# A change to a kernel

A Trainium2 kernel in raw Bass. Each change is traced through the code before it is run; then its result is given, and at the end why.

## The inputs

From the reference program:

~~~python
D_MODEL = 1024
BATCH = 1
SEQ = 1024
DEPTH = 1
PLE_DIM = 256
N_HEADS = 16
N_KV_HEADS = 2
HEAD_DIM = 64
GROUP = N_HEADS // N_KV_HEADS
ATTN_WIDTH = N_HEADS * HEAD_DIM
KV_WIDTH = N_KV_HEADS * HEAD_DIM
CONV_WIDTH = D_MODEL
CONV_KERNEL = 31
WINDOW = 128
BLOCK = 128
ROPE_DIM = HEAD_DIM // 4
ROPE_THETA = 500000.0
N_BRANCH = 2
EPS = 1e-6
MAX_POS_OFFSET = 1024
COL_SIZES = (CONV_WIDTH, CONV_WIDTH, CONV_WIDTH,
             ATTN_WIDTH, KV_WIDTH, KV_WIDTH, ATTN_WIDTH,
             D_MODEL, D_MODEL)
IN_WIDTH = sum(COL_SIZES)
kernel_name = "hybrid_conformer_conv_swa_sink_gated_merge"
_drawn_inputs = setup_inputs
def setup_inputs(seed: int = 0) -> dict:
    key = jax.random.key(seed)
    ks = jax.random.split(key, 20)
    f32 = jnp.float32
    x = jax.random.normal(ks[0], (BATCH, SEQ, D_MODEL), f32)
    p = jax.random.normal(ks[1], (DEPTH, BATCH, SEQ, PLE_DIM), f32)
    offsets = jax.random.randint(ks[2], (BATCH, 1), 0, MAX_POS_OFFSET, dtype=jnp.int32)
    positions = offsets + jnp.arange(SEQ, dtype=jnp.int32)[None, :]
    w_in = jax.random.normal(ks[3], (DEPTH, D_MODEL, IN_WIDTH), f32) * D_MODEL ** -0.5
    ln_pre = 1.0 + 0.05 * jax.random.normal(ks[4], (DEPTH, D_MODEL), f32)
    ln_post = 1.0 + 0.05 * jax.random.normal(ks[5], (DEPTH, D_MODEL), f32)
    w_dw = jax.random.normal(ks[6], (DEPTH, CONV_KERNEL, CONV_WIDTH), f32) * CONV_KERNEL ** -0.5
    b_dw = 0.02 * jax.random.normal(ks[7], (DEPTH, CONV_WIDTH), f32)
    conv_ln_g = 1.0 + 0.05 * jax.random.normal(ks[8], (DEPTH, CONV_WIDTH), f32)
    conv_ln_b = 0.02 * jax.random.normal(ks[9], (DEPTH, CONV_WIDTH), f32)
    w_pw = jax.random.normal(ks[10], (DEPTH, CONV_WIDTH, CONV_WIDTH), f32) * CONV_WIDTH ** -0.5
    sinks = 0.5 * jax.random.normal(ks[11], (DEPTH, N_HEADS), f32)
    w_br_conv = jax.random.normal(ks[12], (DEPTH, CONV_WIDTH, D_MODEL), f32) * CONV_WIDTH ** -0.5
    w_br_attn = jax.random.normal(ks[13], (DEPTH, ATTN_WIDTH, D_MODEL), f32) * ATTN_WIDTH ** -0.5
    w_out = jax.random.normal(ks[14], (DEPTH, D_MODEL, D_MODEL), f32) * D_MODEL ** -0.5
    w_ple_gate = jax.random.normal(ks[15], (DEPTH, D_MODEL, D_MODEL), f32) * D_MODEL ** -0.5
    w_ple_proj = jax.random.normal(ks[16], (DEPTH, PLE_DIM, D_MODEL), f32) * PLE_DIM ** -0.5
    return {"x": x, "p": p, "positions": positions, "w_in": w_in, "ln_pre": ln_pre,
            "ln_post": ln_post, "w_dw": w_dw, "b_dw": b_dw, "conv_ln_g": conv_ln_g,
            "conv_ln_b": conv_ln_b, "w_pw": w_pw, "sinks": sinks, "w_br_conv": w_br_conv,
            "w_br_attn": w_br_attn, "w_out": w_out, "w_ple_gate": w_ple_gate,
            "w_ple_proj": w_ple_proj}
def setup_inputs(seed=0):
    import zlib
    import numpy as np
    out = dict(_drawn_inputs(seed))
    spreads = {}
    factors = {'conv_ln_b': 4.323, 'sinks': 8.0}
    for name, (base, spread) in spreads.items():
        noise = np.random.default_rng([zlib.crc32(name.encode()), seed]).standard_normal(out[name].shape)
        drawn = base * np.exp(spread * noise) if base else spread * noise
        out[name] = __import__('jax').numpy.asarray(drawn.astype(out[name].dtype))
    for name, factor in factors.items():
        out[name] = (out[name] * factor).astype(out[name].dtype)
    return out
~~~

## The kernel

This version passes the check below. Parts that the changes do not touch are left out, as marked.

~~~python
from contextlib import ExitStack
import concourse.bass as bass
from concourse import mybir
F32 = mybir.dt.float32
F32R = mybir.dt.float32r
I32 = mybir.dt.int32
U32 = mybir.dt.uint32
ALU = mybir.AluOpType
ACT = mybir.ActivationFunctionType
AX_X = mybir.AxisListType.X
P = 128
D = 1024
S = 1024
KT = D // P
HALF = 512
PLE_KT = 2
TAPS = 31
PAD = TAPS - 1
# ... lines 19 to 24 stand in the diff
LAST_PARTS = (slice(0, 128), slice(128, 512), slice(512, 768), slice(768, 1024))
NEG = -3.0e38
MAGIC = 12582912.0
TWO_PI = (6.28125, 0.0019350051879882812, 3.0199159819567e-07)
A0 = 0
K_TILE, V_TILE = 32, 33
Q0 = 34
C0 = 42
D0 = 50
# ... lines 34 to 49 left out
def build(nc, dram):
    with ExitStack() as ctx:
        def sem(name):
            return ctx.enter_context(nc.semaphore(name))
        KB = 1024
        start = (nc.sbuf_base + 31) // 32 * 32
        RA, RB, RC, RD, RE = (start + 32 * KB * j for j in range(5))
        W = start + 160 * KB
        G = W + 24 * KB
        def at(name, shape, dt, offset):
            return nc.alloc_sbuf_tensor_at(name, [P] + shape, dt, offset=offset)
# ... lines 61 to 64 left out
        qo = at("qo", [KT, S], F32, RD)
# ... lines 66 to 68 left out
        p_lo = at("p_lo", [PLE_KT, S], F32R, RD + 16 * KB)
        u_size = (4 * (PAD + S) + 31) // 32 * 32
        u = [at(f"u{j}", [PAD + S], F32, RD + 32 * KB - u_size * (2 - j)) for j in range(2)]
        wp_raw = at("wp_raw", [PLE_STEPS, KT * P], F32, RE)
        wp_hi = at("wp_hi", [PLE_STEPS, KT * P], F32R, RE + 8 * KB)
        wp_lo = at("wp_lo", [PLE_STEPS, KT * P], F32R, RE + 16 * KB)
        kdup = at("kdup", [2, S], F32, RE)
        vmix = at("vmix", [NB, P], F32, RE + 8 * KB)
        cos_t = at("cos_t", [S], F32, RE + 12 * KB)
        sin_t = at("sin_t", [S], F32, RE + 16 * KB)
        rtmp = at("rtmp", [S], F32, RE + 20 * KB)
        v_t = at("v_t", [S], F32, RE + 24 * KB)
        k_raw = at("k_raw", [S], F32, RE + 28 * KB)
        probs = [at(f"probs{g}", [HEADS // 2, P], F32, RE + KB * (24, 28)[g]) for g in range(2)]
# ... lines 83 to 88 stand in the diff
        merged = at("merged", [KT, S], F32, RA)
        c_hi = at("c_hi", [KT, S], F32R, RB)
        c_lo = at("c_lo", [KT, S], F32R, RC)
        y_hi = at("y_hi", [KT, S], F32R, RE)
# ... lines 93 to 96 left out
        x1_hi = at("x1_hi", [KT, S], F32R, RE)
# ... lines 98 to 101 left out
        w_hi = at("w_hi", [2, KT * P], F32R, W + 8 * KB)
        w_lo = at("w_lo", [2, KT * P], F32R, W + 16 * KB)
        tanh_t = at("tanh_t", [S], F32, G)
# ... lines 105 to 107 left out
        ring = at("ring", [2, S], F32, G + 4 * KB)
# ... lines 109 to 111 left out
        ident = at("ident", [P], F32, G + 20 * KB)
# ... lines 113 to 127 left out
        psg = ctx.enter_context(nc.psum_tensor("psg", [P, 2, S], F32))
        psb = ctx.enter_context(nc.psum_tensor("psb", [P, 4, HALF], F32))
# ... lines 130 to 145 left out
        ps_free = [sem("ps_free0"), sem("ps_free1")]
# ... lines 147 to 149 left out
        tanh_ready = sem("tanh_ready")
# ... lines 151 to 170 left out
        conv_done = sem("conv_done")
        csum_done = sem("csum_done")
        x_again = [sem(f"x_again{n}") for n in range(4)]
        ple_loaded = sem("ple_loaded")
# ... lines 175 to 180 stand in the diff
        unpacked = [sem(f"unpacked{n}") for n in range(2)]
        last_roped = sem("last_roped")
        rope_done = sem("rope_done")
        k_dup = sem("k_dup")
# ... lines 185 to 192 left out
        turned = sem("turned")
        pt_masked = sem("pt_masked")
        pt_copied = sem("pt_copied")
        pv_done = sem("pv_done")
        o_ready = sem("o_ready")
# ... lines 198 to 201 left out
        stored = sem("stored")
        XT, XR, PT, WALL, COLS, CONST, POS, SINKS, OUT = (dram[n] for n in (
            "xT", "x_rows", "pT", "weights", "cols", "masks", "positions", "sinks_b", "outT"))
        GATES, PLE = dram["gates"], dram["ple"]
# ... lines 206 to 213 stand in the diff
            return cols[:, k + COL[name]:k + COL[name] + 1]
        class Chain:
            def __init__(self, eng, s):
                self.eng, self.s, self.base, self.n = eng, s, 0, 0
            def step(self, ins):
# ... lines 219 to 222 left out
            def enter(self, i, per, first=0):
                self.before, self.per = self.base + self.n, per
                self.base, self.n = (i - first) * per + self.before, 0
# ... lines 226 to 232 left out
        def ple_freed(t):
            slot = ple_slot(t)
# ... lines 235 to 244 left out
        def _(sp):
            def load_weights(step, slot, need=None):
                if need is not None:
                    sp.wait_ge(w_lo_ready, need)
                sp.dma_start(w_raw[:, slot, :], WALL[:, step, :]).then_inc(w_loaded[slot], 16)
# ... lines 250 to 253 left out
            sp.dma_start(p_raw[:, 0, 0:HALF], PT[:, 0, 0:HALF]).then_inc(p_loaded[0], 16)
            sp.dma_start(p_raw[:, 0, HALF:], PT[:, 0, HALF:]).then_inc(p_loaded[1], 16)
            sp.dma_start(wp_raw[:, 0, FIRST:], WALL[:, 0, FIRST:]).then_inc(wp_loaded[0], 16)
            sp.dma_start(p_raw[:, 1, :], PT[:, 1, :]).then_inc(p_loaded[2], 16)
            for c in range(NB):
                if c == 2:
                    sp.dma_start(wp_raw[:, 1, :], WALL[:, 1, :]).then_inc(wp_loaded[1], 16)
                if c == 4:
                    sp.dma_start(ident[:], CONST[:, 0, :]).then_inc(ident_loaded, 16)
# ... lines 263 to 280 left out
            def pack(j):
                n, c = pack_of(j)
                sp.wait_ge(ps_free[j % 2], (Q0 + j) // 2 + 5)
                for par in range(2):
                    sp.dma_start(packs[n][32 * c + 16 * par:32 * c + 16 * par + ROT, :],
                                 qo[par * HD:par * HD + ROT, j, :]).then_inc(packed[n], 16)
            def unpack(n):
                sp.wait_ge(rope_done, n + 1)
                for j in range(3 * n, 3 * n + 3):
                    c = pack_of(j)[1]
                    for par in range(2):
                        sp.dma_start(qo[par * HD:par * HD + ROT, j, :],
                                     packs[n][32 * c + 16 * par:32 * c + 16 * par + ROT, :]).then_inc(unpacked[n], 16)
            sp.wait_ge(ps_free[0], K_TILE // 2 + 5)
            for g in range(2):
                for half in range(2):
                    sp.dma_start(kdup[half * HD + ROT:(half + 1) * HD, g, :],
                                 k_raw[g * HD + ROT:(g + 1) * HD, :]).then_inc(k_dup, 16)
# ... lines 299 to 301 left out
            for g in range(2):
                sp.dma_start(packs[0][ROT * g:ROT * g + ROT, :], k_raw[g * HD:g * HD + ROT, :]).then_inc(packed[0], 16)
# ... lines 304 to 307 left out
            for g in range(2):
                for half in range(2):
                    sp.dma_start(kdup[half * HD:half * HD + ROT, g, :], packs[0][ROT * g:ROT * g + ROT, :]).then_inc(k_dup, 16)
# ... lines 311 to 333 left out
        def _(pe):
            def product(slot, rhs_hi, rhs_lo, ready=None, kts=KT, wslot=0, wk=0, halves=(0, 1), beside=None):
                for k in range(kts):
# ... lines 337 to 341 left out
                    for n, (w, r) in enumerate(passes):
                        for h in halves:
                            mm = nc.tensor.matmul(psg[:, slot, h * HALF:(h + 1) * HALF],
# ... lines 345 to 348 left out
            def first_pair():
                order = [(slot, k) for k in range(KT - 3) for slot in range(2)]
                order += [(slot, k) for slot in range(2) for k in range(KT - 3, KT)]
                for slot, k in order:
# ... lines 353 to 357 left out
                    for n, (w, r) in enumerate(((w_hi, h_hi), (w_lo, h_hi), (w_hi, h_lo))):
                        if slot == 0 and n == 2:
                            pe.wait_ge(lo_ready, k + 1)
                        for h in range(2):
                            mm = nc.tensor.matmul(psg[:, slot, h * HALF:(h + 1) * HALF], w[:, slot, k * P:(k + 1) * P],
# ... lines 363 to 374 left out
            def late_pair(first, rhs_hi, rhs_lo, ready, half):
# ... lines 376 to 378 left out
                for slot, k in order:
# ... lines 380 to 384 left out
                    for n, (w, r) in enumerate(((w_hi, rhs_hi), (w_lo, rhs_hi), (w_hi, rhs_lo))):
                        mm = nc.tensor.matmul(psg[:, slot, cols_h], w[:, slot, k * P:(k + 1) * P], r[:, k, cols_h],
# ... lines 387 to 399 left out
            def mean_square(ready, count, blocks=range(NB), bank=2):
                pe.wait_ge(ready, count)
                for c in blocks:
                    mm = nc.tensor.matmul(psb[:, bank, c:c + 1], sums[:, c * P:(c + 1) * P], ones[:, 0:1],
                                          start=True, stop=True)
                mm.then_inc(msq_done, 1)
            def broadcast(n, banks=(0, 1), source=diag, first=0):
                pe.wait_ge(diag_ready, n)
                dg = source[:].rearrange("p c q -> p (c q)")
                for h, bank in enumerate(banks, first):
                    mm = nc.tensor.matmul(psb[:, bank, :], ones[:], dg[:, h * HALF:(h + 1) * HALF], start=True, stop=True)
                mm.then_inc(bcast_done, 1)
            def ple_pass(t, k, n, h):
                slot = ple_slot(t)
# ... lines 414 to 416 left out
                mm = nc.tensor.matmul(out, w[:, t // 4, cols_k], r[:, k, h * HALF:(h + 1) * HALF],
                                      start=(k == 0 and n == 0), stop=(k == PLE_KT - 1 and n == 2))
                if (k, n, h) == (PLE_KT - 1, 2, 1):
                    mm.then_inc(tile_done, 1)
# ... lines 421 to 461 left out
            def turn_values(k):
# ... lines 463 to 465 left out
                for c in range(NB):
                    mm = nc.tensor.transpose(psb[:, 2 + c // 4, (c % 4) * P:(c % 4 + 1) * P], v_t[:, c * P:(c + 1) * P], ident[:])
                mm.then_inc(v_turned, 1)
# ... lines 469 to 471 left out
            def scores(p, jp):
# ... lines 473 to 478 left out
                if p == 1 and jp == 0:
                    pe.wait_ge(last_roped, 2)
                if p == 3 and jp == 0:
                    pe.wait_ge(last_roped, 3)
                if p == 9 and jp == 0:
                    pe.wait_ge(last_roped, 4)
                if p == 13 and jp == 0:
                    pe.wait_ge(last_roped, 5)
                if i == 0:
                    pe.wait_ge(v_ready, 4)
                if 1 <= p <= 2:
                    pe.wait_ge(prev_used, i - 1)
# ... lines 491 to 502 stand in the diff
                                                  kdup[rows, g, keys:keys + width], start=True, stop=True)
                mm.then_inc(scores_done, 1)
# ... lines 505 to 538 stand in the diff
                n, h = divmod(p, 2)
                t = C0 + n
                half = slice(h * HALF, (h + 1) * HALF)
                scores(p, 0)
# ... lines 543 to 570 stand in the diff
                pe.wait_ge(csum_done, KT + 1)
# ... lines 572 to 580 stand in the diff
            pairs(D0 + 2, D0 + 6, h_hi, h_lo)
            tile(D0 // 2 + 3, 0, h_hi, h_lo, beside=lambda k: mean_square(var_summed, KT + 1) if k == 1 else None)
            tile(D0 // 2 + 3, 1, h_hi, h_lo, beside=lambda k: broadcast(3, source=diag_ln) if k == 1 else None)
            pairs(E0, F0, o_hi, o_lo, KT)
            pairs(F0, G0, c_hi, c_lo, 2 * KT)
# ... lines 586 to 595 left out
        def _(pool):
# ... lines 597 to 612 left out
            nc.gpsimd.tensor_scalar(cos_t[:], cos_t[:], -2.0, 1.0, ALU.mult, ALU.add).then_inc(trig_ready, 1)
            nc.gpsimd.tensor_scalar(sin_t[:], sin_t[:], cols[:, COL_SGN:COL_SGN + 1], None, ALU.mult).then_inc(trig_ready, 1)
# ... lines 615 to 620 left out
        def _(act):
            def settled():
                act.nop(nofuse=True)
            def high(a2, j):
                act.wait_ge(w_loaded[j % 2], (a2 + j // 2) * 16 + 16)
                act.wait_ge(tile_done, a2 * 2 + (j + KT - 1))
                nc.scalar.activation(w_hi[:, j % 2, :], w_raw[:, j % 2, :], ACT.Copy).then_inc(w_hi_ready, 1)
            def product_done(a2, j):
                act.wait_ge(tile_done, a2 * 2 + (j + KT + 1))
            def read_out(a2, j):
                act.wait_ge(ps_free[j], a2 + 5)
            def split_high(dst, k, src, scale=1.0):
                settled()
                nc.scalar.activation(dst[:, k, :], src, ACT.Copy, scale=scale).then_inc(hi_ready, 1)
            def spill(dst, slot):
                act.dma_start(dst, ring[:, slot, :]).then_inc(spilled[slot], 16)
            act.wait_ge(w_first_loaded, 16)
            nc.scalar.activation(wp_hi[:, 0, 0:FIRST], wp_raw[:, 0, 0:FIRST], ACT.Copy).then_inc(w_first_hi, 1)
            for n, (k, part) in enumerate(P_PARTS):
                if n == 2:
                    act.wait_ge(wp_loaded[0], 16)
                    nc.scalar.activation(wp_hi[:, 0, FIRST:], wp_raw[:, 0, FIRST:], ACT.Copy).then_inc(w_hi_ready, 1)
                act.wait_ge(p_loaded[min(n, 2)], 16)
                nc.scalar.activation(p_hi[:, k, part], p_raw[:, k, part], ACT.Copy).then_inc(p_hi_ready, 1)
            def read_ple(t):
                slot = ple_slot(t)
                src = psb[:, 2:4, :].rearrange("p b s -> p (b s)") if slot is None else psg[:, slot, :]
                act.wait_ge(tile_done, t + 1)
                nc.scalar.activation(ple_out[:, t, :], src, ACT.Copy).then_inc(ple_freed(t), PLE_FREES[t])
# ... lines 650 to 653 left out
            def first_high(j):
                act.wait_ge(w_loaded[j], 16)
                nc.scalar.activation(w_hi[:, j, :], w_raw[:, j, :], ACT.Copy).then_inc(w_hi_ready, 1)
# ... lines 657 to 662 left out
            nc.scalar.activation(wp_hi[:, 1, :], wp_raw[:, 1, :], ACT.Copy).then_inc(w_hi_ready, 1)
# ... lines 664 to 674 left out
            def glu_and_merge(i, first=False):
# ... lines 676 to 678 left out
                nc.scalar.activation(tanh_t[:], psg[:, 0, :], ACT.Tanh, scale=0.5).then_inc(ps_free[0], 1)
# ... lines 680 to 684 left out
                nc.scalar.activation(ring[:, 0, :], psg[:, 0, :], ACT.Tanh, scale=0.5).then_inc(ps_free[0], 1)
# ... lines 686 to 691 left out
                nc.scalar.activation(ring[:, 1, :], psg[:, 1, :], ACT.Tanh, scale=0.5).then_inc(ps_free[1], 1)
# ... lines 693 to 698 left out
            nc.scalar.activation(v_t[:], cos_t[:], ACT.Sin, scale=0.5).then_inc(sin_ready, 1)
# ... lines 700 to 702 left out
            nc.scalar.activation(k_raw[:], psg[:, 0, :], ACT.Copy).then_inc(ps_free[0], 1)
# ... lines 704 to 706 left out
            nc.scalar.activation(v_t[:], psg[:, 1, :], ACT.Copy).then_inc(ps_free[1], 1)
            def query_pair(i, conv_over=False):
                for j in range(2):
# ... lines 710 to 714 left out
                    nc.scalar.activation(qo[:, i * 2 + j, :], psg[:, j, :], ACT.Copy).then_inc(ps_free[j], 1)
# ... lines 716 to 718 left out
            upper_half, lower_half = slice(0, HD), slice(HD, P)
            nc.scalar.activation(vmix[upper_half], turned_values[upper_half], ACT.Copy).then_inc(v_ready, 1)
            nc.scalar.activation(vmix[lower_half, 1:], turned_values[lower_half, 0:NB - 1], ACT.Copy).then_inc(v_ready, 1)
            nc.scalar.activation(vmix[lower_half, 0, :], turned_values[lower_half, 0, :], ACT.Copy).then_inc(v_ready, 1)
            query_pair(1)
            query_pair(2, True)
            nc.scalar.activation(v_last[lower_half], turned_values[lower_half, NB - 1, :], ACT.Copy).then_inc(v_ready, 1)
            query_pair(KT // 2 - 1)
# ... lines 727 to 733 stand in the diff
                if p > 1:
                    act.wait_ge(turned, p - 1)
                for h in range(8):
                    head = slice(8 * g + h, 8 * g + h + 1)
                    src = probs[g][:, h, :] if p < 2 else score_banks(h // 4)[:, h % 4, P:]
                    ex = nc.scalar.activation(probs[g][:, h, :], src, ACT.Exp, bias=nmax[:, head], scale=SCALE,
                                              accum_out=denom[:, head])
                    if p > 1 and h % 4 == 3:
                        ex.then_inc(scores_read, 1)
                g8 = slice(8 * g, 8 * g + 8)
                nc.scalar.activation(esink[:, g8], esink[:, g8], ACT.Exp).then_inc(exp_done, 1)
# ... lines 745 to 766 stand in the diff
                if h == 1:
                    high((C0 + n) // 2, n % 2 + 2)
            for p in range(2 * NB):
                if p > 0:
                    gate_half(p - 1)
                if p == 0:
                    high(C0 // 2, 1)
# ... lines 774 to 790 left out
            def square_conv(c):
# ... lines 792 to 794 left out
                nc.scalar.activation(ring[:, c % 2, :], conv[:, c, :], ACT.Square).then_inc(sq_made, 1)
            for m in range(KT):
# ... lines 797 to 799 left out
                nc.scalar.activation(tanh_t[:], psg[:, j, :], ACT.Tanh, scale=0.5).then_inc(tanh_ready, 1)
# ... lines 801 to 806 left out
            def load_gate(r, slot, a2):
                act.wait_ge(ps_free[slot], a2 + 4)
                act.dma_start(ring[:, slot, :], GATES[:, r, :]).then_inc(gate_loaded[slot], 16)
            def norm_tanh(k):
# ... lines 811 to 813 left out
                nc.scalar.activation((tanh_t, work)[k % 2][:], conv[:, k, :], ACT.Tanh, bias=half_b[:, k:k + 1],
                                     scale=half_g[:, k:k + 1]).then_inc(ln_tanh, 1)
# ... lines 816 to 847 left out
            def x_back(h, k):
                act.dma_start(x_ring[:, k % 4, :], XT[:, k, h * HALF:(h + 1) * HALF]).then_inc(x_again[k % 4], 16)
            for k in range(4):
                x_back(0, k)
            def w_out_tile(a2, j, m, h):
                half = slice(h * HALF, (h + 1) * HALF)
# ... lines 854 to 857 left out
                nc.scalar.activation(square[:], psg[:, j, half], ACT.Square).then_inc(ps_free[j], 1)
                high(a2, j + 2)
            def x1_high(h, k):
                half = slice(h * HALF, (h + 1) * HALF)
                act.wait_ge(full_ready, (3 + h) * KT + k + 1)
                nc.scalar.activation(x1_hi[:, k, half], wout[:, k, half], ACT.Copy).then_inc(hi_ready, 1)
                if (h, k) < (1, KT - 4):
                    x_back(h + (k + 4) // KT, (k + 4) % KT)
            def gate_tile(a2, j, m, h, more=True):
                half = slice(h * HALF, (h + 1) * HALF)
# ... lines 868 to 891 left out
        def _(dve):
            own = Chain(dve, vec)
            stt = nc.vector.scalar_tensor_tensor
# ... lines 895 to 928 left out
            def read_ple(t):
                slot = ple_slot(t)
# ... lines 931 to 939 left out
            first, second = slice(0, NB // 2), slice(NB // 2, NB)
# ... lines 941 to 951 left out
            for k in range(KT + 1):
                if k < KT:
                    dve.wait_ge(x_loaded[k], 16)
                    stt(conv[:, k, :], conv[:, k, :], col("ln_pre", k), banks01, ALU.mult, ALU.mult).then_inc(full_ready, 1)
# ... lines 956 to 980 left out
            def conv_input(i):
# ... lines 982 to 985 left out
                stt(u[i % 2][:, PAD:], tanh_t[:], 1.0, psg[:, 1, :], ALU.add, ALU.mult).then_inc(ps_free[1], 1)
            def add_to_mean(i):
                dve.wait_ge(conv_done, i + 2)
                dve.wait_ge(csum_done, i + 1)
                nc.vector.tensor_tensor(sums[:], sums[:], conv[:, i, :], ALU.add).then_inc(csum_done, 1)
            def conv_steps():
                for i in range(KT):
# ... lines 993 to 1010 left out
                    nc.vector.tensor_tensor(acc, acc, work[:], ALU.add).then_inc(conv_done, 1)
# ... lines 1012 to 1023 left out
            def rope(n, rows, columns, loaded):
                t, rotated = packs[n][0:rows, columns], rtmp[0:rows, columns]
                dve.wait_ge(packed[n], loaded)
                dve.wait_ge(trig_ready, 2)
                dve.nop(nofuse=True)
                own.step(nc.vector.stream_shuffle(rotated, t, swap))
                own.wait()
                own.step(nc.vector.tensor_tensor(rotated, rotated, sin_t[0:rows, columns], ALU.mult))
# ... lines 1032 to 1040 stand in the diff
                    dve.wait_ge(last_roped, before)
                own.wait()
                own.step(nc.vector.stream_shuffle(rotated, t, swap))
                own.wait()
                own.step(nc.vector.tensor_tensor(rotated, rotated, sin_t[:, columns], ALU.mult))
                own.step(nc.vector.tensor_tensor(kept, t, cos_t[:, columns], ALU.mult))
                own.wait()
                own.step(nc.vector.tensor_tensor(t[0:ROT], kept[0:ROT], rotated[0:ROT], ALU.add))
                nc.vector.tensor_tensor(t[HD:HD + ROT], kept[HD:HD + ROT], rotated[HD:HD + ROT], ALU.add).then_inc(last_roped, 1)
# ... lines 1050 to 1062 left out
            def maxima(p, jp):
# ... lines 1064 to 1067 left out
                if n == 0:
                    four_scores = probs[g][:, 4 * jp:4 * jp + 4, :]
                    stt(four_scores, heads(upper_q[:], 4), NEG, score_banks(jp)[:, :, P:], ALU.mult, ALU.add).then_inc(prev_used, 1)
                else:
                    four_scores = score_banks(jp)[:, :, P:]
                    nc.vector.copy_predicated(four_scores, heads(upper_q[:].bitcast(U32), 4),
                                              score_banks(jp)[:, :, 0:P]).then_inc(prev_used, 1)
# ... lines 1075 to 1084 left out
            def normalise(p):
# ... lines 1086 to 1088 left out
                own.step(nc.vector.tensor_tensor(denom[:, g8], denom[:, g8], esink[:, g8], ALU.add))
                own.wait()
                own.step(nc.vector.reciprocal(rden[:, g8], denom[:, g8]))
                own.wait()
                for jp in range(2):
                    hs = four(g, jp)
                    four_probs = probs[g][:, 4 * jp:4 * jp + 4, :]
                    nc.vector.tensor_tensor(four_probs, four_probs,
                                            rden[:, hs].rearrange("p (h a) -> p h a", a=1).to_broadcast([P, 4, P]),
                                            ALU.mult).then_inc(probs_ready, 1)
            def mask_turned(p, side):
# ... lines 1100 to 1106 stand in the diff
                                        ALU.mult).then_inc(pt_masked, 1)
            def gate_half(p):
                n, h = divmod(p, 2)
# ... lines 1110 to 1117 stand in the diff
                    tile_low(C0 + n + 2)
            def value_steps():
                dve.wait_ge(v_ready, 4)
                upper_half, lower_half = slice(0, HD), slice(HD, P)
                nc.vector.tensor_tensor(vstep[upper_half], vmix[upper_half, 0:NB - 1, :], vmix[upper_half, 1:NB, :],
                                        ALU.subtract).then_inc(vstep_ready, 1)
                nc.vector.tensor_tensor(vstep[lower_half, 0:NB - 2, :], vmix[lower_half, 2:NB, :], vmix[lower_half, 1:NB - 1, :],
                                        ALU.subtract).then_inc(vstep_ready, 1)
                nc.vector.tensor_tensor(vstep[lower_half, NB - 2, :], v_last[lower_half], vmix[lower_half, NB - 1, :],
                                        ALU.subtract).then_inc(vstep_ready, 1)
            for p in range(2 * NB):
# ... lines 1129 to 1131 left out
                if p > 0:
                    gate_half(p - 1)
                if p == 0:
                    rope_in_place(KT - 1, LAST_PARTS[0], 1)
# ... lines 1136 to 1144 stand in the diff
                    mask_turned(p - 1, 0)
                    next_low(p - 1)
                    mask_turned(p - 1, 1)
                normalise(p)
# ... lines 1149 to 1152 left out
            def centre(c):
                dve.wait_ge(mean_done, 1)
                stt(conv[:, c, :], banks01, -1.0 / D, conv[:, c, :], ALU.mult, ALU.add).then_inc(centred, 1)
            def add_to_variance(c):
                dve.wait_ge(sq_made, c + 1)
                dve.wait_ge(var_summed, c + 1)
                nc.vector.tensor_tensor(sums[:], sums[:], ring[:, c % 2, :], ALU.add).then_inc(var_summed, 1)
            own.wait()
            for m in range(KT):
# ... lines 1162 to 1165 left out
                dve.wait_ge(tanh_ready, m + (2 * KT + 1))
                stt(work[:], tanh_t[:], 1.0, psg[:, j, :], ALU.add, ALU.mult).then_inc(ps_free[j], 1)
                tile_low(D0 + m + 2)
                dve.wait_ge(ps_free[j], a2 + 5)
                nc.vector.tensor_tensor(qo[:, m, :], qo[:, m, :], work[:], ALU.mult).then_inc(full_ready, 1)
# ... lines 1171 to 1177 left out
            def norm_scale(k):
                dve.wait_ge(bcast_done, 3)
                nc.vector.tensor_tensor(conv[:, k, :], conv[:, k, :], banks01, ALU.mult).then_inc(ln_scaled, 1)
            def norm_finish(k):
# ... lines 1182 to 1184 left out
                stt(conv[:, k, :], (tanh_t, work)[k % 2][:], 1.0, conv[:, k, :], ALU.add, ALU.mult).then_inc(ln_full, 1)
# ... lines 1186 to 1190 left out
            for m in range(KT):
# ... lines 1192 to 1202 left out
                stt(merged[:, m, :], ring[:, j, :], 1.0, psg[:, j, :], ALU.add, ALU.mult).then_inc(ps_free[j], 1)
                tile_low(E0 + m + 2)
            c_low(KT - 1)
            with dve.Fori(0, KT // 2) as i:
                for j in range(2):
# ... lines 1208 to 1210 left out
                    nc.vector.tensor_tensor(work[:], psg[:, j, :], ring[:, j, :], ALU.mult).then_inc(ps_free[j], 1)
                    low(i * 2 + (j + F0 + 2 + PLE_STEPS), j)
                    split_low(y_lo, y_hi, m, work[:], m + (3 * KT + 1), 0.5)
            with dve.Fori(0, KT // 2) as i:
                for j in range(2):
# ... lines 1216 to 1218 left out
                    stt(work[:], ring[:, j, :], 1.0, psg[:, j, :], ALU.add, ALU.mult).then_inc(ps_free[j], 1)
                    dve.wait_ge(ps_free[j], i + (G0 // 2 + 5))
                    nc.vector.tensor_tensor(merged[:, m, :], merged[:, m, :], work[:], ALU.add).then_inc(full_ready, 1)
# ... lines 1222 to 1225 left out
            def add_square(a2, j, m, h):
                half = slice(h * HALF, (h + 1) * HALF)
                dve.wait_ge(ps_free[j], a2 + 5)
                dve.wait_ge(sq_used, m + h * KT)
                nc.vector.tensor_tensor(sums[:, half], sums[:, half], square[:], ALU.add).then_inc(sq_used, 1)
            def x1_full(h, k):
                half = slice(h * HALF, (h + 1) * HALF)
# ... lines 1233 to 1236 left out
                nc.vector.tensor_tensor(wout[:, k, half], wout[:, k, half], x_ring[:, k % 4, :], ALU.add).then_inc(full_ready, 1)
            def x1_low(h, k):
                half = slice(h * HALF, (h + 1) * HALF)
# ... lines 1240 to 1247 left out
            def gate_tiles(h, ms):
                half = slice(h * HALF, (h + 1) * HALF)
# ... lines 1250 to 1281 left out
def kernel(x, p, positions, w_in, ln_pre, ln_post, w_dw, b_dw, conv_ln_g, conv_ln_b,
# ... lines 1283 to 1291 left out
    first = np.stack([glu, val, gconv, gattn], axis=2).reshape(P, 4 * KT, KT * P)
# ... lines 1293 to 1323 left out
~~~

## The check

Each version is built for the chip and then run in the instruction-level simulator with its race detector on. The run must end, and the outputs must be finite and agree with the reference within bounds. A version can fail by a data race, a semaphore race, a deadlock, NaN or inf, wrong values, a read of memory that it has not written, or a refusal by the build. The simulator fills memory that was never written with NaN and refuses most reads of bytes that still belong to an earlier tile. The race detector takes semaphore waits and drains, with what follows from them, as order. Queue order serves between TensorE's matmuls and transposes, except in the row-tile case below; on another engine it does not order a compute instruction's write after an earlier compute instruction's read, whatever the distance. It also counts as data races, when nothing orders them, two engines on one PSUM bank and 32-partition quadrant, reads included; two matmuls from different row tiles of one tiling mode into one bank and quadrant; and two Pool instructions in which different Q7 cores both read or both write the same 16 partitions, the cores being counted from each operand's start partition. A wait on an engine's compute instruction covers its earlier compute instructions. Most reads of SBUF or PSUM bytes last written under another tensor's name are refused, padding included.

## Change 1, to the kernel above

~~~diff
--- before.py
+++ after.py
@@ -19,6 +19,7 @@
 HEADS = 16
 NB = S // P
 HD = 64
+SUB = 32
 EPS = 1e-6
 SCALE = HD ** -0.5
 ROT = 16
@@ -83,6 +84,7 @@
         packs = [at(f"pack{n}", [S], F32, RE + 24 * KB) for n in range(2)]
         pt_all = at("pt_all", [2, HEADS // 2, HD], F32, G + 12 * KB)
         pt_prev = at("pt_prev", [HEADS // 2, HD], F32, RE + 20 * KB)
+        gate_val = at("gate_val", [HALF], F32, RE + 22 * KB)
         vstep = at("vstep", [NB - 1, P], F32, RE + 12 * KB)
         o_hi = at("o_hi", [KT, S], F32R, RE)
         o_lo = at("o_lo", [KT, S], F32R, RD)
@@ -175,6 +177,7 @@
         vstep_ready = sem("vstep_ready")
         half_done = sem("half_done")
         half_free = sem("half_free")
+        gated = sem("gated")
         mean_done = sem("mean_done")
         centred = sem("centred")
         packed = [sem(f"packed{n}") for n in range(2)]
@@ -206,8 +209,21 @@
         banks01 = psb[:, 0:2, :].rearrange("p b s -> p (b s)")
         def score_banks(jp):
             return psb[:, 2 * jp:2 * jp + 2, :].rearrange("p b (h k) -> p (b h) k", h=2)
-        turn_banks = psg[:, 1, :].rearrange("p (side h q) -> p side h q", side=2, h=HEADS // 2)
-        out_banks = psg[:, 1, :].rearrange("p (side m q) -> p m side q", side=2, m=HEADS // 2)[:, 0:HEADS // 4]
+        psg_banks = psg[:].rearrange("p slot (b c) -> p (slot b) c", b=2)
+        QUARTER = HALF // 2
+        LAST_P = 2 * NB - 1
+        def gate_bank(p):
+            return psg_banks[:, 3 * (p % 2), :]
+        def bank_pair(p):
+            return slice(2, 4) if p % 2 or p > LAST_P else slice(0, 2)
+        def whole_bank(p):
+            return 2 if p % 2 == 0 else 1
+        def turn_place(p, side, jp):
+            if p == LAST_P:
+                return 2 + side, jp * QUARTER
+            if side == 0:
+                return whole_bank(p), jp * QUARTER
+            return bank_pair(p).start + jp, 0
         def four(g, jp):
             return slice(8 * g + 4 * jp, 8 * g + 4 * jp + 4)
         def col(name, k):
@@ -491,12 +507,12 @@
                 elif p > 2:
                     pe.wait_ge(scores_read, i - 5)
                 for j2 in range(2):
-                    for sub in range(1 if n == 0 else 2):
+                    for sub in range(1 if n == 0 else P // SUB):
                         for par in range(2):
                             rows = slice(par * HD, par * HD + HD)
-                            queries = slice(n * P, (n + 1) * P) if n == 0 else slice(n * P + sub * HD, n * P + sub * HD + HD)
-                            out_rows = slice(0, P) if n == 0 else slice(sub * HD, sub * HD + HD)
-                            first, width = (P, P) if n == 0 else (sub * HD, 2 * P - HD)
+                            queries = slice(n * P, (n + 1) * P) if n == 0 else slice(n * P + sub * SUB, n * P + sub * SUB + SUB)
+                            out_rows = slice(0, P) if n == 0 else slice(sub * SUB, sub * SUB + SUB)
+                            first, width = (P, P) if n == 0 else (sub * SUB, P + SUB)
                             keys = n * P - P + first
                             mm = nc.tensor.matmul(psb[out_rows, 2 * jp + par, j2 * 2 * P + first:j2 * 2 * P + first + width],
                                                   qo[rows, 4 * g + 2 * jp + j2, queries],
@@ -505,34 +521,47 @@
             def turn(p):
                 g = p % 2
                 pe.wait_ge(probs_ready, 2 * p + 2)
-                if p == 0:
-                    pe.wait_ge(ps_free[1], C0 // 2 + 4)
+                if p < LAST_P:
+                    half_evicted(p)
+                if p in (1, LAST_P):
+                    pe.wait_ge(o_ready, p)
+                for jp in range(2):
+                    for h in range(4):
+                        for side in range(2):
+                            queries = slice(side * HD, side * HD + HD)
+                            bank, first = turn_place(p, side, jp)
+                            mm = nc.tensor.transpose(psg_banks[:, bank, first + h * HD:first + h * HD + HD],
+                                                     probs[g][queries, 4 * jp + h, :], ident[queries, queries])
+                mm.then_inc(turned, 1)
+            def half_evicted(p):
+                n, h = divmod(p, 2)
+                if h == 0:
+                    pe.wait_ge(half_free, n + 1)
                 else:
-                    pe.wait_ge(o_ready, p)
-                for h in range(HEADS // 2):
-                    for side in range(2):
-                        queries = slice(side * HD, side * HD + HD)
-                        mm = nc.tensor.transpose(turn_banks[:, side, h, :], probs[g][queries, h, :], ident[queries, queries])
-                mm.then_inc(turned, 1)
-            def out_of(side, par):
-                return psg[par * HD:(par + 1) * HD, 1, side * HALF:side * HALF + 4 * HD]
+                    pe.wait_ge(ps_free[n % 2], (C0 + n) // 2 + 5)
+            def out_of(p, side, par):
+                return psg_banks[par * HD:(par + 1) * HD, bank_pair(p + 1).start + side, QUARTER:HALF]
             def heads_of(turned_rows, par):
                 return turned_rows.rearrange("p (jp par j) q -> p par jp (j q)", jp=2, par=2)[:, par]
             def outputs(p):
                 n, g = divmod(p, 2)
                 gs = slice(g * HD, (g + 1) * HD)
+                if p < LAST_P:
+                    half_evicted(p + 1)
+                if p > 0:
+                    pe.wait_ge(o_ready, p)
                 if n > 0:
                     pe.wait_ge(pt_masked, 2 * p - 2)
                     pe.wait_ge(vstep_ready, 3)
                     for side in range(2):
                         rows = slice(side * HD, side * HD + HD)
                         for par in range(2):
-                            nc.tensor.matmul(out_of(side, par), vstep[rows, n - 1, gs], heads_of(pt_prev[rows], par),
+                            nc.tensor.matmul(out_of(p, side, par), vstep[rows, n - 1, gs], heads_of(pt_prev[rows], par),
                                              start=True, stop=False)
-                pe.wait_ge(pt_copied, p + 1)
+                pe.wait_ge(pt_copied, 2 * p + 2)
                 for side in range(2):
                     for par in range(2):
-                        mm = nc.tensor.matmul(out_of(side, par), vmix[:, n, gs], heads_of(pt_all[:, side], par),
+                        mm = nc.tensor.matmul(out_of(p, side, par), vmix[:, n, gs], heads_of(pt_all[:, side], par),
                                               start=(n == 0), stop=True)
                 mm.then_inc(pv_done, 1)
             def attention(p):
@@ -543,28 +572,30 @@
                 scores(p, 1)
                 if p > 1:
                     outputs(p - 2)
+                if p > 2:
+                    turn(p - 1)
                 if h == 0:
                     pe.wait_ge(w_lo_ready, t + PLE_STEPS + 1)
                 if n == 0:
-                    pe.wait_ge(ps_free[0], C0 // 2 + 4)
-                elif h == 0:
-                    pe.wait_ge(half_free, n)
+                    pe.wait_ge(ps_free[h], C0 // 2 + 4)
                 else:
-                    pe.wait_ge(ps_free[(t - 1) % 2], (t - 1) // 2 + 5)
+                    half_evicted(p - 2)
                 for k in range(KT):
-                    if p > 0 and k == (6 if p == 1 else 5 if p == 2 else 2):
+                    if (p, k) in ((1, 6), (2, 5)):
                         turn(p - 1)
                     for m, (w, r) in enumerate(((w_hi, h_hi), (w_lo, h_hi), (w_hi, h_lo))):
-                        mm = nc.tensor.matmul(psg[:, 0, half], w[:, t % 2, k * P:(k + 1) * P], r[:, k, half],
+                        mm = nc.tensor.matmul(gate_bank(p), w[:, t % 2, k * P:(k + 1) * P], r[:, k, half],
                                               start=(k == 0 and m == 0), stop=(k == KT - 1 and m == 2))
                 mm.then_inc((half_done, tile_done)[h], 1)
             for p in range(2 * NB):
                 attention(p)
             def attention_end(k):
                 if k == 1:
-                    turn(2 * NB - 1)
-                elif k == 4:
-                    outputs(2 * NB - 1)
+                    outputs(LAST_P - 1)
+                elif k == 2:
+                    turn(LAST_P)
+                elif k == 5:
+                    outputs(LAST_P)
             def conv_mean(k):
                 if k != 1:
                     return
@@ -572,9 +603,9 @@
                 for h in range(2):
                     mm = nc.tensor.matmul(psb[:, h, :], ones[:], sums[:, h * HALF:(h + 1) * HALF], start=True, stop=True)
                 mm.then_inc(mean_done, 1)
-            outputs(2 * NB - 2)
             pe.wait_ge(half_free, NB)
-            pe.wait_ge(ps_free[1], D0 // 2 + 4)
+            pe.wait_ge(pt_copied, 2 * LAST_P)
+            pe.wait_ge(o_ready, LAST_P - 1)
             tile(D0 // 2, 0, h_hi, h_lo, beside=attention_end)
             pe.wait_ge(o_ready, 2 * NB)
             tile(D0 // 2, 1, h_hi, h_lo, beside=conv_mean)
@@ -727,7 +758,15 @@
             def copy_turned(p):
                 act.wait_ge(turned, p + 1)
                 act.wait_ge(pv_done, p)
-                nc.scalar.activation(pt_all[:], turn_banks, ACT.Copy).then_inc(pt_copied, 1)
+                if p == LAST_P:
+                    for side in range(2):
+                        nc.scalar.activation(pt_all[:, side].rearrange("p h q -> p (h q)"), psg_banks[:, 2 + side, :],
+                                             ACT.Copy).then_inc(pt_copied, 1)
+                    return
+                nc.scalar.activation(pt_all[:, 0].rearrange("p h q -> p (h q)"), psg_banks[:, whole_bank(p), :],
+                                     ACT.Copy).then_inc(pt_copied, 1)
+                nc.scalar.activation(pt_all[:, 1].rearrange("p (jp h) q -> p jp (h q)", jp=2),
+                                     psg_banks[:, bank_pair(p), 0:QUARTER], ACT.Copy).then_inc(pt_copied, 1)
             def exps(p):
                 g = p % 2
                 act.wait_ge(max_ready, p + 1)
@@ -745,22 +784,25 @@
             def copy_outputs(p):
                 n, g = divmod(p, 2)
                 act.wait_ge(pv_done, p + 1)
-                nc.scalar.activation(qo[:, 4 * g:4 * g + 4, n * P:(n + 1) * P].rearrange("p m (b q) -> p m b q", b=2),
-                                     out_banks, ACT.Copy).then_inc(o_ready, 1)
+                if 1 <= p < LAST_P - 1:
+                    act.wait_ge(turned, p + 2)
+                nc.scalar.activation(qo[:, 4 * g:4 * g + 4, n * P:(n + 1) * P].rearrange("p m (b q) -> p b m q", b=2),
+                                     psg_banks[:, bank_pair(p + 1), QUARTER:HALF].rearrange("p b (m q) -> p b m q", m=4), ACT.Copy).then_inc(o_ready, 1)
             def gate_half(p):
                 n, h = divmod(p, 2)
                 half = slice(h * HALF, (h + 1) * HALF)
                 if h == 0:
                     act.wait_ge(half_done, n + 1)
-                    if n > 0:
-                        act.wait_ge(half_free, n)
                 else:
                     product_done((C0 + n) // 2, n % 2)
-                    if n > 0:
-                        act.wait_ge(ps_free[(n - 1) % 2], (C0 + n - 1) // 2 + 5)
-                nc.scalar.activation(tanh_t[:, half], psg[:, 0, half], ACT.Tanh, scale=0.5).then_inc(tanh_ready, 1)
+                if p > 1:
+                    act.wait_ge(gated, p - 1)
+                nc.scalar.activation(tanh_t[:, half], gate_bank(p), ACT.Tanh, scale=0.5).then_inc(tanh_ready, 1)
+                if p > 0:
+                    act.wait_ge(gated, p)
+                nc.scalar.activation(gate_val[:], gate_bank(p), ACT.Copy).then_inc((half_free, ps_free[n % 2])[h], 1)
             def spill_gate(n):
-                read_out((C0 + n) // 2, n % 2)
+                act.wait_ge(gated, 2 * n + 2)
                 spill(GATES[:, n + KT, :], n % 2)
             def next_high(p):
                 n, h = divmod(p, 2)
@@ -1032,9 +1074,9 @@
                 own.step(nc.vector.tensor_tensor(t, t, cos_t[0:rows, columns], ALU.mult))
                 own.wait()
                 nc.vector.tensor_tensor(t, t, rotated, ALU.add).then_inc(rope_done, 1)
-            def rope_in_place(j, columns, before, kept=None):
+            def rope_in_place(j, columns, before, kept=None, rotated=None):
                 dve.wait_ge(ps_free[j % 2], (Q0 + j) // 2 + 5)
-                t, rotated = qo[:, j, columns], rtmp[:, columns]
+                t, rotated = qo[:, j, columns], rtmp[:, columns] if rotated is None else rotated
                 kept = work[:, columns] if kept is None else kept
                 dve.wait_ge(rope_done, 2)
                 if before:
@@ -1100,7 +1142,7 @@
                 if p < 2:
                     return
                 rows = slice(side * HD, side * HD + HD)
-                dve.wait_ge(pt_copied, p + 1)
+                dve.wait_ge(pt_copied, 2 * p + 1 + side)
                 dve.wait_ge(pv_done, p)
                 nc.vector.tensor_tensor(pt_prev[rows], pt_all[rows, side],
                                         mixed[rows, rows].rearrange("p (a q) -> p a q", a=1).to_broadcast([HD, HEADS // 2, HD]),
@@ -1110,8 +1152,11 @@
                 half = slice(h * HALF, (h + 1) * HALF)
                 dve.wait_ge(tanh_ready, p + 1)
                 dve.wait_ge(spilled[n % 2], (n // 2) * 16 + 16 * 8)
-                stt(ring[:, n % 2, half], tanh_t[:, half], 1.0, psg[:, 0, half], ALU.add, ALU.mult).then_inc(
-                    (half_free, ps_free[n % 2])[h], 1)
+                if h == 0:
+                    dve.wait_ge(half_free, n + 1)
+                else:
+                    dve.wait_ge(ps_free[n % 2], (C0 + n) // 2 + 5)
+                stt(ring[:, n % 2, half], tanh_t[:, half], 1.0, gate_val[:], ALU.add, ALU.mult).then_inc(gated, 1)
             def next_low(p):
                 n, h = divmod(p, 2)
                 if h == 1:
@@ -1136,9 +1181,9 @@
                     rope_in_place(KT - 1, LAST_PARTS[1], 2)
                 if p == 1:
                     tile_low(C0 + 1)
-                    rope_in_place(KT - 1, LAST_PARTS[2], 3, rtmp[:, 0:2 * P])
+                    rope_in_place(KT - 1, LAST_PARTS[2], 3, rtmp[:, 0:2 * P], rtmp[:, 2 * P:4 * P])
                 if p == 2:
-                    rope_in_place(KT - 1, LAST_PARTS[3], 4, rtmp[:, 0:2 * P])
+                    rope_in_place(KT - 1, LAST_PARTS[3], 4, rtmp[:, 0:2 * P], rtmp[:, 2 * P:4 * P])
                 if p == 3:
                     value_steps()
                 if p > 0:
~~~

### Trace

1. Hunks in order.
- `SUB = 32`: new constant for score sub-blocks.
- `gate_val` [HALF] F32 at RE+22 KB: 2 KB, RE+22..24 KB.
- `gated` semaphore.
- `turn_banks`/`out_banks` go. `psg_banks` (4 banks), `gate_bank(p)` = bank 0 or 3, `bank_pair`, `whole_bank`, `turn_place` arrive.
- `scores`: for n>0, four sub-blocks of 32 query rows, width 160.
- `turn`, `half_evicted`, `out_of`, `outputs`: new banks and waits; `pt_copied` counts 2 per p.
- `attention`: `turn(p-1)` moves ahead of the gate matmuls for p>2; gate waits change.
- `attention_end` and the tail waits change.
- ACT: `copy_turned` in two parts, `copy_outputs`, `gate_half` with a copy to `gate_val`, `spill_gate` on `gated`.
- DVE: `rope_in_place` takes `rotated`; `mask_turned` waits; `gate_half` reads `gate_val`.

2. `gate_val` bytes. `rtmp` is RE+20..24 KB, `pt_prev` is 8×64×4 = 2 KB at RE+20..22 KB. `rtmp[:, 2P:4P]` is bytes 1024..2048, so RE+21..22 KB; `rtmp[:, 0:2P]` is RE+20..21 KB. Neither meets `gate_val`. Earlier ropes use `rtmp[:, columns]`: part 0 is columns 0..128, part 1 is 128..512, inside RE+20..22 KB. Who last uses `rtmp` 512..1024? `rope_in_place(KT - 2, slice(0, S), 0)`, after `rope_done` 2. ACT's first `gate_val` write, in `gate_half(0)`, follows `exps(0)`, which waits `max_ready` ≥ 1, posted by DVE after that rope; that chain orders the bytes. With the old code part 2 used `rtmp[:, 512:768]`, which would collide; the new argument moves it. `kept` in parts 2 and 3 uses disjoint columns from `rotated`, widths 256 = 256. Parts 2 and 3 write `rtmp` at p=1 and p=2, while `mask_turned` writes `pt_prev` first at p−1=2, on DVE.

3. Are part 2 and part 3 hazards between themselves closed? `if before: dve.wait_ge(last_roped, before)` with 3 then 4, and `own.wait()` precedes the shuffle. Part 1 and part 2: part 1's rotated covers 128..512, part 2 writes kept 0..256 and rotated 256..512 after `last_roped` 3, which covers part 1's final add and its earlier instructions. Closed by that wait. `pt_prev` at p=3 follows part 3's last add: its order is `own`-based or through `last_roped` 5→PE... scores(13) is later. For a DVE write after DVE reads: `mask_turned(2)` waits `pt_copied` ≥ 5, whose chain runs copy_turned(2) ← turned 3 ← probs_ready for p=2 ← DVE normalise(2) after part 3, whose completion increments cover earlier DVE instructions. Ordered.

4. Scores shape. Sub-block s has queries n·128+32s, keys from n·128−128+32s+… : `first` = 32s, width 160, so columns 32s..32s+160 ≤ 256. Out rows begin at 32s, a legal quadrant start; 32-wide column tile. Two `par` values use row tiles 0 and 64 and go to banks `2*jp+par`, distinct. j2 shares bank with the other half, same row tile. Different `sub` values use other quadrants. For window: query q in the block (local r) needs keys 128+r down to r+1. `maxima` takes `copy_predicated(four_scores, upper_q, banks[:, :, 0:P])`: result column c is prev key c where c>r, else current key c≤r. Prev columns c>r with r in [32s,32s+31]: c ≥ 32s+1, in range. Current columns 128..128+r ≤ 128+32s+31 = 32s+159, in range. The others: `score_banks(...)[:, :, 0:P]` reads columns 0..32s−1, which are not written in this block; columns 128+32s+32.., not written either, lie in `four_scores`. In the old code columns 0..63 of the lower rows and 192..255 of the upper rows were likewise unwritten by that block. Did anything write them earlier? n=0 scores write all rows, columns 128..256, over banks 0..3, so current columns are covered. Columns 0..127 of both j2 halves: psb was wholly written earlier: PLE uses psb[2:4], `turn_values` writes banks 2 and 3, broadcasts write banks 0 and 1 in full 512 columns. So bytes are initialised. For rows where the source is unselected, values do not matter; where selected, they are fresh. But `four_scores` is also the in-place result: for column c>r it is overwritten by prev, so stale current there is replaced. Right.

5. Could stale values be refused as another tensor's? All are `psb`, one name. Accumulate flags: start=True on each; clearing bits in the bank × quadrant only, and each of these is a lone matmul with no accumulation.

6. PSUM plan. Even p: gate bank 0, odd p: gate bank 3. `turn(p)` even: side 0 in bank 2 (`whole_bank`), two jp × 256 = 512 columns; side 1 in `bank_pair(p)`=0,1, columns 0..255. Odd: side 0 in bank 1, side 1 in banks 2,3 columns 0..255. `outputs(p)`: `bank_pair(p+1)`, columns 256..511: p even → banks 2,3; p odd → banks 0,1. Within turn, `side` selects row tile 0 or 64; side 0 and side 1 go to different banks, so row tiles never share one. In `outputs`, side picks bank start+side; vstep matmuls use K=64 rows at tile row 64·side, into bank `side`, and vmix matmuls use K=128.

7. Row tiles across instructions sharing a bank: K=64 vstep (row tile 0 or 64) then K=128 vmix into the same bank: passing code had `out_of(side, par)` in one bank per side also, with the same row split, so the mix is of different tiling modes, and the detector names only "one tiling mode". Successive users of one bank: turn(p) odd side 1 (row 64) writes banks 2,3; outputs(p−1) even side 0 vstep (row 0) writes bank 2 with output rows par. If the two are of one tiling mode, a wait or an explicit drain must order them. Order on PE in attention(P): outputs(P−2), turn(P−1). For P=5: outputs(3) → banks 0,1 cols 256+; turn(4) → bank 2 side 0, banks 0,1 side 1 cols 0..255. So in bank 0 vstep row 0 (outputs 3, side 0) and turn(4) side 1 row 64 come close. Which modes? Transposes: K=64, output 128 partitions? The input is 64 queries × 128 keys, so M=128: tile 64×128. vstep: K=64, M=64 (gs): tile 64×64. Different modes. Between them in bank 0 come the vmix K=128 matmuls as well, full rows. A K=128 matmul uses all row groups; what clears the pair is its different modes.

8. Does `first_mm` in turn damage open groups? outputs(3): vstep start=True per (side, par), then vmix start=False; par picks quadrant pairs 0-1 or 2-3, bank by side; nothing else starts in between. Transposes clear bits afterwards. Transposes into gate banks: turn(4) side 1 writes bank 0, while the gate of p=4 (bank 0) finished in attention(4) and `half_evicted(4)` waits `half_free` ≥ 3. The gate of p=5 goes in bank 3, not touched by turn(4). turn(5): bank 1, banks 2,3 after `half_evicted(5)`. Gate 6 in bank 0 does not meet banks 1..3. Good.

9. Gate bank reuse: gate(p) at bank 3·(p%2). Gate 6 into bank 0: earlier contents are turn(4) side 1 (read by `copy_turned(4)`) and outputs(3) (read by `copy_outputs(3)`), both in bank 0. Within attention(6): outputs(4), waiting `half_evicted(5)`, `o_ready` ≥4, `pt_copied` ≥10, i.e. both copies of turn(4) done and copy_outputs(0..3) done. So bank 0 is free. Then turn(5), needs `half_evicted(5)`. Gate(6) safe. In general before gate(p): `pt_copied` ≥ 2(p−2)+2 covers turn(p−2), `o_ready` ≥ p−2 covers outputs(p−3). Good.

10. outputs(4) → banks 2,3 cols 256..: prior users: turn(4) side 0 in bank 2, copied (`pt_copied` 10); gate 5 bank 3, evicted; turn(3) side 1, banks 2,3, copied earlier. outputs(2), `o_ready`≥4. Then turn(5) writes bank 1 and banks 2,3 cols 0..255 while copy_outputs(4) may read banks 2,3: PE write beside ACT read. `copy_outputs(p)` waits `turned` ≥ p+2 for 1≤p<14, i.e. turn(p+1) finished. Closed. bank 1 for turn(5): outputs(3) read by `o_ready` ≥4, turn(4) side 1 by `pt_copied` 10. For p=0: outputs(0) in attention(2), then turn(1) at k=5 with `pe.wait_ge(o_ready, 1)`; closed. p=14: outputs(14) at `attention_end` k=1, then turn(15) waits `o_ready` 15. Closed.

11. Does copy_turned(p) collide with PE writes? copy_turned(4) reads bank 2 and banks 0,1; after turn(4), PE runs gate(5) (bank 3) in attention(5), then scores (psb), then outputs(4) after the copies. Clear. copy_turned(1) and attention(2): turn(1) at k=5, remainder gate(2) on bank 0; copy reads banks 1,2,3. Clear. turn(0) at p=1,k=6: gate 1 in bank 3, turn in banks 2, 0, 1 with `half_evicted(0)`. Bank 1 and 2 before: gate p=0/1 waits `ps_free[h]` ≥ C0//2+4, both slots. Clear. copy_outputs(4) reads 2,3 after turn(5); gate 5 done, gate 6 bank 0 runs. outputs(5) writes 0,1; turn(6) writes 2 and 0,1 needing outputs(5)'s `o_ready` ≥5, i.e. copy_outputs(4). Clear. ACT's gate reads of bank 3: next writer of bank 3 is outputs(p−1) or turn(p) with `half_evicted`. Clear.

12. Deadlock: turn(p−1) for p>2 precedes gate(p) and needs `probs_ready` 2p and `half_evicted(p−1)`, ACT's gate_half(p−1), which ACT runs at its trip p. outputs(p−2) also needs half_evicted(p−1). ACT trip p: gate_half(p−1) first, then exps(p), copy_turned and copy_outputs somewhere after it, their order not printed here. exps waits `turned` ≥ p−1 (turn(p−2), trip p−1 of PE) and `max_ready`. copy_outputs(p−2) waits `turned` ≥ p, turn(p−1), issued by PE right after outputs(p−2), not needing that copy. turn(p−1) needs normalise(p−1), from DVE trip p−1. outputs(p−2) in attention(p) needs `o_ready` ≥ p−2, copy_outputs(p−3), available once turn(p−2) done. scores(p) needs `scores_read` of p−1. The position of `copy_turned(p-1)` and copy_outputs in ACT's loop is left out.

13. DVE trip p: gate_half(p−1) waits `half_free`/`ps_free` from ACT gate_half(p−1); ACT's `gated` ≥ p−1 for the earlier one is DVE trip p−1. Consistent. `tanh_t[:, half]` WAR: ACT writes for p reuse half of p−2, waits `gated` ≥ p−1. `gate_val` WAR: waits `gated` ≥ p. Closed. Spill: `gated` ≥ 2n+2. Cross-phase: `spill` readers elsewhere wait own counts. `ps_free[n%2]` is still incremented once per n: total unchanged. `half_free` n+1 too.

14. Semaphore order: `half_free` and `ps_free` are now from ACT where DVE formerly posted; `ps_free[j]` is posted in other phases by ACT and DVE. Later D0 tiles have DVE post `ps_free[j]`; ACT's last C0 post precedes through PE. `next_low`/`next_high` are unaffected: weight chains on `tile_done`. Between ACT's neighbouring `half_free` posts one engine. DVE's `tile_low(C0+n+2)` waits are unseen.

15. Tail. Before tile(D0,0): waits `half_free` 8, `pt_copied` ≥30 (turns 0..14), `o_ready` ≥14. tile writes psg slot 0 = banks 0,1. Bank 0,1: outputs(13) freed by `o_ready` 14, turn(14) side 1 copied, gate 14 in bank 0 by `half_free` 8. k=1: outputs(14) → banks 2,3, with `half_evicted(15)`; `ps_free[1]`≥ (42+7)//2+5=29 which is gate_half(15) on ACT. Replaces the removed D0//2+4 = 29: same. turn(15): banks 2,3, all columns, `o_ready` 15. outputs(15): `bank_pair(16)`: 16>15 → slice(2,4), needs `pt_copied` 32. Bank 2/3 by side, columns 256..512: fine. `copy_outputs(15)` reads `bank_pair(16)`. copy_turned(15): per side reads bank 2+side, 512 columns. turn_place first=jp·256 + h·64. Good. The `ps_free[0]` wait of the tile slot 0 is inside `tile`, unseen, with count D0//2+4 = 29 from n=6, met.

16. Operand shape: `out_of` 64 × 256, heads_of 64×(2,256/2) for vstep and 128×(2,256/2) for vmix: par selection, jp 2 × (j q) 128 = 256. Column order in out is (jp, j, q) = m = 2jp+j; qo index 4g+2jp+j matches. Side b matches query halves. copy_turned dst 1: pt_all[:,1] as jp (h q) = 2×256; src banks 2×256. ok. The dims that `rearrange` groups, `(j q)` in `heads_of` and `(h q)` in `copy_turned`, are contiguous. `mask_turned(p, side)` waits 2p+1+side: side 0 after the first copy, side 1 after second; ACT increments are in order. pt_all overwrite: copy_turned(p) waits `pv_done` ≥p, but mask(p−1)'s read must finish: pv_done p follows outputs(p−1), which waits `pt_masked`≥2(p−1)−2. Closed.

17. `qo` writes versus scores: copy_outputs(p) delays, while scores(p+2) etc. read other blocks n; block n, group g was read by scores(p), done. Later qo rope parts: LAST_PARTS columns differ per tile 7. Not newly exposed. In DVE order, `mask_turned(p-1,0)` in trip p waits copy_turned(p−1), which needs turn(p−1) in attention(p), after outputs(p−2), after scores(p,1). scores(p,1) needs `prev_used` (p = 1 and 2), which DVE meets with maxima(p−1), or `scores_read`, which ACT meets with exps(p−1); at p≥3 PE waits `half_evicted(p−1)` from ACT trip p before any copy. maxima(p) on DVE sits in omitted lines around; no cycle appears in the printed ones.

18. Forecast: the banks, counts and overlays all close; no fault was found. Riskiest new access is turn(p+1) writing the banks of outputs(p) beside ACT, closed by `act.wait_ge(turned, p + 2)`. Residual risk sits in the unprinted loop order of ACT, where a cycle would be a deadlock, and in stale score columns. A pass is expected.

Verdict before the run: it passes the check (chance of passing: 71 in 100).

### Result

The version passed the check. It also gave the right result on a Trainium2 chip.

## Why change 1 passed

A near version failed with a data race:

~~~text
PsumBankConflict: PSUM bank conflict (core 0): Activation READ(psg) and the earlier PE WRITE(psg) both use PSUM bank 1, partitions 0-31, and nothing orders them: the earlier instruction is PE instruction #2267 and engine Activation is only synchronized with PE instructions through #2250.
Prior Instruction I-1178 :  PE Matmult out=[dt.float32@psg_set+512:[[2048, 128], [1, 64]]] in=[dt.float32@ident_103_set+8256:[[128, 64], [1, 64]], dt.float32@probs1_71_set+65536:[[1024, 64], [1, 128]]] start_tensor_calc=True stop_tensor_calc=True is_transpose=True tile_size=(64, 128) tile_position=(64, 0) 
[cut]
~~~

From that version to this one (the hunks that bear on the fault; 8 others are left out):

~~~diff
--- before.py
+++ after.py
@@ -213,15 +213,16 @@
         QUARTER = HALF // 2
         LAST_P = 2 * NB - 1
+        def gate_bank(p):
+            return psg_banks[:, 3 * (p % 2), :]
+        def bank_pair(p):
+            return slice(2, 4) if p % 2 or p > LAST_P else slice(0, 2)
+        def whole_bank(p):
+            return 2 if p % 2 == 0 else 1
         def turn_place(p, side, jp):
+            if p == LAST_P:
+                return 2 + side, jp * QUARTER
             if side == 0:
-                return 2, jp * QUARTER
-            if p == LAST_P:
-                return 3, jp * QUARTER
-            return ((p % 2, 3)[jp], 0)
-        def out_banks(p):
-            if p >= LAST_P - 1:
-                return slice(2, 4), 0
-            x = (p + 1) % 2
-            return slice(x, 4, 3 - x), QUARTER
+                return whole_bank(p), jp * QUARTER
+            return bank_pair(p).start + jp, 0
         def four(g, jp):
             return slice(8 * g + 4 * jp, 8 * g + 4 * jp + 4)
@@ -521,9 +522,7 @@
                 g = p % 2
                 pe.wait_ge(probs_ready, 2 * p + 2)
-                if p == 0:
-                    pe.wait_ge(ps_free[1], C0 // 2 + 4)
                 if p < LAST_P:
                     half_evicted(p)
-                else:
+                if p in (1, LAST_P):
                     pe.wait_ge(o_ready, p)
                 for jp in range(2):
@@ -782,7 +785,8 @@
                 n, g = divmod(p, 2)
                 act.wait_ge(pv_done, p + 1)
-                banks, first = out_banks(p)
+                if 1 <= p < LAST_P - 1:
+                    act.wait_ge(turned, p + 2)
                 nc.scalar.activation(qo[:, 4 * g:4 * g + 4, n * P:(n + 1) * P].rearrange("p m (b q) -> p b m q", b=2),
-                                     psg_banks[:, banks, first:first + QUARTER].rearrange("p b (m q) -> p b m q", m=4), ACT.Copy).then_inc(o_ready, 1)
+                                     psg_banks[:, bank_pair(p + 1), QUARTER:HALF].rearrange("p b (m q) -> p b m q", m=4), ACT.Copy).then_inc(o_ready, 1)
             def gate_half(p):
                 n, h = divmod(p, 2)
~~~

The delicate place is PSUM bank sharing between `outputs(p)` and `turn(p + 1)`. Both use `bank_pair(p + 1)`: columns 256 to 511 for the outputs, 0 to 255 for side 1 of the turn (the last turn, `turn(15)`, takes all 512 columns of both banks). Separate columns do not help, because the Trainium skill's PSUM page states that two engines on one bank and quadrant collide; the message applies the same rule.

Two lines keep ACT's `copy_outputs` apart from those transposes. For 1 ≤ p < 14, `act.wait_ge(turned, p + 2)` puts the read after the turn. For p = 0 and p = 14, `if p in (1, LAST_P): pe.wait_ge(o_ready, p)` puts the turn after the read.

The near version had neither for p below 14. Its `out_banks` put even outputs in banks 1 and 3, and its `turn_place` put side 1 of odd turns there too, while `copy_outputs` waited only for `pv_done`. The message names a transpose of `probs1` from rows 64 on into bank 1, column 0: the second transpose of an odd turn. ACT is synchronized through #2250, 17 before #2267. Fifteen gate matmuls (k = 0 to 4, three each) plus two transposes make 17, so the pair is likely `copy_outputs(0)` with `turn(1)`. In this version the `o_ready` wait orders that pair; of the pairs with later p in the near version the message says nothing.

The trace in hindsight. The forecast was right. Step 10 decided it: it closed `copy_outputs` against the next turn for middle p by `turned`, and for p = 0 and p = 14 by `o_ready`. Step 18 names only the `turned` wait, though the near failure fits the p = 0 case that Step 10 closes by `o_ready`. Steps 12 and 18 left the order of ACT's loop open, since those lines are left out; the pass settles that no deadlock follows from it in this version, and that the stale score columns of Step 4 do no harm under the check.

To carry over. When matmul outputs and transposes are repacked into different columns of shared PSUM banks, check for each trip, the first and last included, that a wait orders the other engine's read against the next PE write to the same bank and quadrant.
